# A change to a kernel

A Trainium2 kernel in Tile for eight cores. Each change is traced through the code before it is run; then its result is given, and at the end why.

## The inputs

From the reference program:

~~~python
D_MODEL = 2048
BATCH = 1
SEQ = 256
DEPTH = 2
NORM_EPS = 1e-6
MLSTM_HEADS = 8
MLSTM_DQK = D_MODEL // 16
MLSTM_DV = D_MODEL // 8
MLSTM_CHUNK = 64
SSD_D_INNER = D_MODEL
SSD_HEADDIM = 64
SSD_HEADS = SSD_D_INNER // SSD_HEADDIM
SSD_STATE = 128
SSD_GROUPS = 8
SSD_CONV = 4
SSD_CHUNK = 128
ATTN_HEADS = 16
ATTN_HEAD_DIM = D_MODEL // ATTN_HEADS
MOBA_BLOCK = 256
MOBA_TOPK = 3
MOBA_Q_CHUNK = 16
ROPE_THETA = 10000.0
D_FF = (8 * D_MODEL + 3 * 256 - 1) // (3 * 256) * 256
MLSTM_QK_W = MLSTM_HEADS * MLSTM_DQK
MLSTM_V_W = MLSTM_HEADS * MLSTM_DV
SSD_BC_W = SSD_GROUPS * SSD_STATE
SSD_XBC_W = SSD_D_INNER + 2 * SSD_BC_W
IN_SPLITS = (MLSTM_QK_W, MLSTM_QK_W, MLSTM_V_W, MLSTM_V_W, MLSTM_HEADS, MLSTM_HEADS,
             SSD_D_INNER, SSD_XBC_W, SSD_HEADS)
IN_COLS = sum(IN_SPLITS)
MIX_W = MLSTM_V_W + SSD_D_INNER
kernel_name = 'hybrid_mlstm_ssd_moba_block'
~~~

The reference program's inputs, by name, type and shape, before any split over the cores:

~~~text
x: bfloat16 [1, 256, 2048]
l0_norm_mix: bfloat16 [2048]
l0_w_in: bfloat16 [2048, 12336]
l0_mlstm_gate_bias: bfloat16 [16]
l0_mlstm_norm: bfloat16 [2048]
l0_ssd_conv_w: bfloat16 [4, 4096]
l0_ssd_conv_b: bfloat16 [4096]
l0_ssd_dt_bias: bfloat16 [32]
l0_ssd_a_log: bfloat16 [32]
l0_ssd_d: bfloat16 [32]
l0_ssd_norm: bfloat16 [2048]
l0_w_out: bfloat16 [4096, 2048]
l0_norm_ffn: bfloat16 [2048]
l0_ffn_gate: bfloat16 [2048, 5632]
l0_ffn_up: bfloat16 [2048, 5632]
l0_ffn_down: bfloat16 [5632, 2048]
l1_norm_mix: bfloat16 [2048]
l1_w_qkv: bfloat16 [2048, 6144]
l1_w_o: bfloat16 [2048, 2048]
l1_norm_ffn: bfloat16 [2048]
l1_ffn_gate: bfloat16 [2048, 5632]
l1_ffn_up: bfloat16 [2048, 5632]
l1_ffn_down: bfloat16 [5632, 2048]
final_norm: bfloat16 [2048]
~~~

## The kernel

This version passes the check below. Parts that the changes do not touch are left out, as marked.

~~~python
import numpy as np
import concourse.tile as tile
from concourse import mybir, bass
BF = mybir.dt.bfloat16
F32 = mybir.dt.float32
H16 = mybir.dt.float16
ALU = mybir.AluOpType
AF = mybir.ActivationFunctionType
AX = mybir.AxisListType
A8 = ("core_a", "core_b", "hbm")
EPS = 1e-6
HS = 2.0 ** -5
NEG = -1.0e30
GROUPS = [list(range(8))]
def input_shard_spec():
    col = (None, A8)
    return {
# ... lines 18 to 27 left out
        "l1_w_o": col,
# ... lines 29 to 42 left out
def kernel(tc, ins, outs):
    nc = tc.nc
    V, S, P, T, SP = nc.vector, nc.scalar, nc.gpsimd, nc.tensor, nc.sync
    pid = SP.partition_id()
# ... lines 47 to 49 left out
    with (
        tc.manual_schedule(engines={ET.PE, ET.Pool, ET.SP, ET.DVE, ET.Activation}),
        tc.sbuf_pool(name="wts", bufs=1) as wp,
        tc.sbuf_pool(name="cst", bufs=1) as cp,
        tc.sbuf_pool(name="xch", bufs=1) as xp,
        tc.sbuf_pool(name="wk", bufs=1) as wk,
        tc.psum_pool(name="acc", bufs=4) as pacc,
        tc.psum_pool(name="sm", bufs=4) as psm,
    ):
        def acc(shape, dt=F32, name="acc"):
            return pacc.tile(shape, dt, tag="acc", name=name)
        def sm(shape, dt=F32, name="sm"):
            return psm.tile(shape, dt, tag="sm", name=name)
        ident = cp.tile([128, 128], BF, name="ident")
        tri = cp.tile([128, 256], BF, name="tri")
        maskp = cp.tile([128, 2, 128], F32, name="maskp")
        maskb = cp.tile([128, 128], BF, name="maskb")
        ones = cp.tile([128, 128], BF, name="ones")
        onesf = cp.tile([128, 128], F32, name="onesf")
        identf = cp.tile([128, 128], F32, name="identf")
        identh = cp.tile([128, 128], H16, name="identh")
        mhalf = cp.tile([128, 2], F32, name="mhalf")
        P.memset(ident[:], 0.0)
        P.affine_select(out=ident[:], in_=ident[:], compare_op=ALU.not_equal, fill=1.0,
                        base=0, pattern=[[-1, 128]], channel_multiplier=1)
        V.memset(ones[:], 1.0)
        V.memset(onesf[:], 1.0)
        V.memset(mhalf[:], -0.5)
# ... lines 78 to 85 stand in the diff
            while n > 0 and paced[n - 1][1] <= left:
# ... lines 87 to 95 stand in the diff
                ld(t[:, k:k + 4], src[:, k:k + 4], us)
        x = ins["x"]
        stg = xp.tile([128, 6, 2048], BF, name="stg", tag="hb")
        xn = [stg[:, 0], stg[:, 1]]
        sqj, sqj2 = stg[:, 2], stg[:, 3]
        xT = stg[:, 4:6].bitcast(H16).rearrange("p a (k t) -> p (a k) t", t=256)
        s0 = xp.tile([128, 8256], BF, name="s0", tag="mx")
        cdg = s0[:, 0:2048].rearrange("p (i f) -> p i f", i=16)
        wg = s0[:, 2048:2816].rearrange("p (k f) -> p k f", k=16)
        gst = wk.tile([48, 128], BF, name="gst")
        win = ins["l0_w_in"].rearrange("(k p) c -> p k c", p=128)
        cw = ins["l0_ssd_conv_w"]
        cb = ins["l0_ssd_conv_b"]
        xcut = (0, 512, 1280, 2048)
        for c0, c1 in zip(xcut, xcut[1:]):
            SP.dma_start(out=xn[0][:, c0:c1], in_=x[0, 0:128, c0:c1])
            S.dma_start(out=xn[1][:, c0:c1], in_=x[0, 128:256, c0:c1])
            if c0 == 0:
                SP.dma_start(out=gst[0:16, :], in_=ins["l0_norm_mix"].rearrange("(k p) -> k p", p=128))
        warm = wk.tile([128, 2], F32, name="warm")
        S.activation(warm[:], mhalf[:], AF.Exp)
# ... lines 117 to 127 left out
        def ld_in(w, c0, n, step):
            for k in range(0, 16, step):
                SP.dma_start(out=w[:, k:k + step], in_=win[:, k:k + step, bass.ds(pid * n + c0, n)])
        ld_in(wxs, 8208, 256, 4)
        SP.dma_start(out=brow[:, 0:16], in_=ins["l0_mlstm_gate_bias"][:].unsqueeze(0))
        SP.dma_start(out=brow[:, 16:48], in_=ins["l0_ssd_dt_bias"][:].unsqueeze(0))
        SP.dma_start(out=brow[:, 48:52], in_=ins["l0_ssd_a_log"][:].unsqueeze(0))
        SP.dma_start(out=brow[:, 52:56], in_=ins["l0_ssd_d"][:].unsqueeze(0))
# ... lines 136 to 140 left out
        for i, nm in enumerate(gains):
            SP.dma_start(out=gst[36 + 2 * i:38 + 2 * i, :], in_=ins[nm].rearrange("(i p) -> i p", p=128))
# ... lines 143 to 146 left out
        for b in range(2):
            SP.dma_start(out=xo[:, b, :], in_=x[0, b * 128:(b + 1) * 128, bass.ds(pid * 256, 256)])
        rope = cp.tile([128, 2, 256], H16, name="rope")
        SP.dma_start(out=rope[:].rearrange("p c t -> p (c t)"), in_=rope_dram[:, :])
        wout = wp.tile([128, 32, 256], BF, name="wout")
        wov = ins["l0_w_out"].rearrange("(k p) c -> p k c", p=128)
# ... lines 153 to 156 left out
        def load_gu(l, c):
            c0, c1 = CH[c]
            t = wp.tile([128, 2, 16, c1 - c0], BF, name=f"gu{c}", tag=f"gu{c}")
            for i, nm in enumerate(("gate", "up")):
                src = ins[f"l{l}_ffn_{nm}"].rearrange("(k p) c -> p k c", p=128)[:, :, c0:c1]
                step = 4 - 2 * c
                for k in range(0, 16, step):
                    ld(t[:, i, k:k + step], src[:, k:k + step], 0.8 - 0.1 * c)
            gu[l, c] = t
        def load_down(l):
            d = ins[f"l{l}_ffn_down"].rearrange("(r q) c -> r q c", r=8)
            wdn = [wp.tile([128, 8, 256], BF, name=f"wdn{j}", tag=f"d{j}") for j in range(5)]
            wdh = wp.tile([128, 4, 256], BF, name="wdh", tag="dh")
            for j in range(5):
                for r in range(0, 8, 4):
                    ld(wdn[j][:, r:r + 4], d[r:r + 4, j * 128:(j + 1) * 128, :].rearrange("r p c -> p r c"))
            for u in range(2):
                ld(wdh[u * 64:(u + 1) * 64, :, :],
                   d.rearrange("(q u) n c -> u n q c", u=2)[u, 640:704, :, :], 0.4)
            return wdn, wdh
        load_gu(0, 0)
        load_gu(0, 1)
        def rstd_col(out, ss, mult, eps):
            n = ss.shape[-1]
            V.tensor_scalar(out=out, in0=ss, scalar1=mult, scalar2=eps, op0=ALU.mult, op1=ALU.add)
            P.tensor_tensor(out=out, in0=out, in1=mhalf[:, 0:n], op=ALU.pow)
        def diag(col):
            dg = wk.tile([128, 128], F32, name="dg", tag="dg", bufs=2)
            V.tensor_scalar(out=dg[:], in0=identf[:], scalar1=col, scalar2=None, op0=ALU.mult)
            return dg
        def rep_row(out_ps, col):
            T.matmul(out_ps, lhsT=onesf[:], rhs=diag(col)[:], start=True, stop=True)
        def rep2(name, cols):
            ps = sm([128, 256], name=name)
# ... lines 191 to 202 stand in the diff
        dgs = [wk.tile([128, 128], BF, name=f"dgs{b}") for b in range(2)]
        def square_sums(i):
            c = slice(xcut[i], xcut[i + 1])
            S.activation(sqj[:, c], xn[0][:, c], AF.Square, accum_out=ssq[:, i, 0:1])
            V.scalar_tensor_tensor(out=sqj2[:, c], in0=xn[1][:, c], scalar=1.0, in1=xn[1][:, c],
                                   op0=ALU.mult, op1=ALU.mult, accum_out=ssq[:, i, 1:2])
        square_sums(0)
        ppid = P.partition_id()
        P.dma_start(out=gst[16:24, :], in_=cw[:, bass.ds(ppid * 256, 256)].rearrange("j (i p) -> j i p", p=128))
        P.dma_start(out=gst[24:28, :], in_=cw[:, bass.ds(ppid * 128 + 2048, 128)])
        P.dma_start(out=gst[28:32, :], in_=cw[:, bass.ds(ppid * 128 + 3072, 128)])
        P.dma_start(out=gst[32:34, :], in_=cb[bass.ds(ppid * 256, 256)].rearrange("(i p) -> i p", p=128))
        P.dma_start(out=gst[34:35, :], in_=cb[bass.ds(ppid * 128 + 2048, 128)].unsqueeze(0))
        P.dma_start(out=gst[35:36, :], in_=cb[bass.ds(ppid * 128 + 3072, 128)].unsqueeze(0))
        rstd_col(sc0[:], ssq[:, 0, :], 1.0 / xcut[1], EPS)
        P.memset(tri[:], 1.0)
        P.affine_select(out=tri[:, 0:128], in_=tri[:, 0:128], compare_op=ALU.is_ge, fill=0.0,
                        base=0, pattern=[[1, 128]], channel_multiplier=-1)
        P.memset(maskp[:], 0.0)
        P.affine_select(out=maskp[:], in_=maskp[:], compare_op=ALU.is_ge, fill=NEG,
# ... lines 223 to 230 left out
        for b in range(2):
            V.tensor_tensor(out=dgs[b][:], in0=ident[:], in1=sc0b[:, b:b + 1].to_broadcast([128, 128]), op=ALU.mult)
        gp = sm([128, 48], BF, name="gp")
# ... lines 234 to 247 left out
        gps = [acc([128, 48], name=f"ps_g{b}") for b in range(2)]
# ... lines 249 to 251 left out
        for k in range(16):
            pt = (acc if k % 3 == 2 else sm)([128, 256], name="pt")
            for b in range(2):
                T.matmul(pt[:, b * 128:(b + 1) * 128], lhsT=xn[b][:, k * 128:(k + 1) * 128], rhs=dgs[b][:], start=True, stop=True)
            if k % 2 == 0:
                S.activation(xT[:, k, :], pt[:], AF.Copy, scale=gmix[:, k:k + 1])
            else:
                V.tensor_scalar(out=xT[:, k, :], in0=pt[:], scalar1=gmix[:, k:k + 1], scalar2=None, op0=ALU.mult)
# ... lines 260 to 271 left out
        bp = sm([128, 56], name="bp")
        T.matmul(bp[:], lhsT=ones[0:1, :], rhs=brow[:, 0:56], start=True, stop=True)
        V.tensor_copy(bsb[:], bp[:])
        V.tensor_tensor(out=rs0[:], in0=rs0[:], in1=rt0[:], op=ALU.mult)
# ... lines 276 to 280 left out
        def proj(w, c0, name, hooks=()):
            ps = acc([128, 256], name=name)
            for k in range(16):
                for n, f in hooks:
# ... lines 285 to 288 left out
        rr_dg = [diag(rs0[:, h:h + 1]) for h in range(2)]
        def rows_rr():
            ps = sm([128, 256], name="rrp")
            for h in range(2):
                T.matmul(ps[:, h * 128:(h + 1) * 128], lhsT=onesf[:], rhs=rr_dg[h][:], start=True, stop=True)
# ... lines 294 to 304 left out
        def gates():
# ... lines 306 to 311 left out
            V.tensor_scalar(out=yg[:, :, 0:1], in0=g48[:, :, bass.ds(vpid + 8, 1)], scalar1=-1.0, scalar2=None, op0=ALU.mult)
            V.tensor_copy(yg[:, :, 1:5], g48[:, :, bass.ds(vpid * 4 + 16, 4)])
# ... lines 314 to 319 left out
            V.tensor_copy(icol[:], g48[:, :, bass.ds(vpid, 1)].rearrange("p b o -> p (b o)"))
# ... lines 321 to 337 left out
        def conv_in(i, ps):
            xpads[i] = wk.tile([128, 260], H16, name="xpad", tag="xpad", bufs=2)
            V.memset(xpads[i][:, 0:3], 0.0)
            V.tensor_tensor(out=xpads[i][:, 3:259], in0=ps[:], in1=rr[:], op=ALU.mult)
        def conv(i):
            cps = sm([128, 256], name="cps")
            for j in range(4):
                T.matmul(cps[:], lhsT=cdg[:, i * 4 + j, :], rhs=xpads[i][:, j:j + 256], start=(j == 0), stop=(j == 3))
            th = wk.tile([128, 256], F32, name="th", tag="t256", bufs=6)
            ca = wk.tile([128, 256], F32, name="ca", tag="t256", bufs=6)
# ... lines 348 to 355 left out
        def cum_cols():
            ncp = sm([128, 2, 5], name="ncp")
# ... lines 358 to 365 left out
        def bc(i, b, r):
            return hl[i][:, b, r:r + 1].to_broadcast([128, 128])
        def cum_rows(ps, r, extra_i=False):
            ops = []
            for i in range(2):
                ops.append((ps[:, 0:256], bc(i, 0, r), tri[:, 0:256]))
            for i in range(2):
                ops.append((ps[:, 128:256], bc(i, 1, r), tri[:, 0:128]))
            if extra_i:
                for b in range(2):
                    for i in range(2):
                        ops.append((ps[:, b * 128:(b + 1) * 128], bc(i, b, 5), ident[:]))
            run(ops)
# ... lines 379 to 381 left out
        def decay(q, Q, col):
            em = wk.tile([128, 2, 128], F32, name="em", tag="t256", bufs=6)
# ... lines 384 to 387 left out
        def ssd_decay(r):
            rp = sm([128, 256], name="rp")
# ... lines 390 to 392 left out
        def mlstm_decay():
            ap_ = sm([128, 256], name="ap_")
# ... lines 395 to 401 left out
            junk = wk.tile([128, 128], F32, name="junk", tag="t256", bufs=6)
# ... lines 403 to 408 left out
        def z_out(j, ps):
            zz = wk.tile([128, 256], F32, name="zz", tag="t256", bufs=6)
            t1 = wk.tile([128, 256], F32, name="t1", tag="t256", bufs=6)
# ... lines 412 to 415 left out
        def ssd_x():
            for b in range(2):
                tp = sm([128, 256], H16, name="tp")
                for i in range(2):
                    T.transpose(tp[:, i * 128:(i + 1) * 128], cvo[:, i, b * 128:(b + 1) * 128], identh[:])
                V.tensor_tensor(out=xd[:, b, :].rearrange("p (r c) -> p r c", r=4), in0=tp[:].rearrange("p (r c) -> p r c", r=4),
                                in1=spl[:, b, 1:5].unsqueeze(2).to_broadcast([128, 4, 64]), op=ALU.mult)
        def ssd_g():
            cbp = sm([128, 384], name="cbp")
# ... lines 425 to 430 left out
        qT = wk.tile([128, 256], H16, name="qT", tag="pe", bufs=2)
        kT = wk.tile([128, 256], H16, name="kT", tag="pe", bufs=2)
        def mlstm_g():
            qkp = sm([128, 384], name="qkp")
# ... lines 435 to 439 left out
        sqy = wk.tile([128, 2, 256], H16, name="sqy", tag="sq", bufs=2)
        def ssd_y():
            yp = acc([128, 2, 256], name="yp")
# ... lines 443 to 454 left out
        def sq_sums(sq, name):
            ps = sm([128, 2], name=name)
# ... lines 457 to 466 left out
        sqm = wk.tile([128, 2, 256], H16, name="sqm", tag="sq", bufs=2)
# ... lines 468 to 470 left out
        def y_out(cc):
# ... lines 472 to 475 left out
            inc = cc.remote_dma_broadcast_einops(mxy, yT[:].rearrange("p j t -> p (j t)"),
                                                 remote_sem=cc.sems[2], repeat="R p f -> S p R f")
            cc.wait_inc(cc.sems[2], inc, acquire=[mxy])
        def m_num():
            nump = acc([128, 2, 256], name="nump")
# ... lines 481 to 483 left out
            stp = sm([128, 4], name="stp")
# ... lines 485 to 498 left out
        def o_tanh(h, ps):
            t = slice(h * 128, (h + 1) * 128)
            t1 = wk.tile([128, 2, 128], F32, name="t1", tag="t256", bufs=6)
            V.tensor_tensor(out=t1[:], in0=ps[:], in1=rr[:, t].unsqueeze(1).to_broadcast([128, 2, 128]), op=ALU.mult)
            S.activation(t1[:], t1[:], AF.Tanh, scale=0.5)
            return t1
        def o_gate(h, t1):
            t = slice(h * 128, (h + 1) * 128)
            V.scalar_tensor_tensor(out=hq[:, :, t], in0=t1[:], scalar=1.0, in1=hq[:, :, t], op0=ALU.add, op1=ALU.mult)
        def m_out(dg):
            rmp = sm([128, 256], name="rmp")
            for h in range(2):
                t = slice(h * 128, (h + 1) * 128)
                T.matmul(rmp[:, t], lhsT=onesf[:], rhs=dg[h][:], start=True, stop=True)
            return rmp
        def m_send(cc, h, rmp):
            t = slice(h * 128, (h + 1) * 128)
            V.tensor_tensor(out=hm[:, h], in0=hq[:, :, t], in1=rmp[:, t].unsqueeze(1).to_broadcast([128, 2, 128]), op=ALU.mult)
            inc = cc.remote_dma_broadcast_einops(mxh[:, h], hm[:, h].rearrange("p j t -> p (j t)"),
                                                 remote_sem=cc.sems[h], repeat="R p f -> S p R f")
            cc.wait_inc(cc.sems[h], inc, acquire=[mxh[:, h]])
        def xres_in():
            for j in range(2):
                tp = sm([128, 256], BF, name="tp")
# ... lines 523 to 549 left out
        V.tensor_tensor(out=qT[:], in0=p[:], in1=rr[:], op=ALU.mult)
# ... lines 551 to 555 left out
        V.tensor_tensor(out=kT[:], in0=p[:], in1=rr[:], op=ALU.mult)
        down = {}
        def add_part(ps, mul=1.0):
            V.scalar_tensor_tensor(out=xres[:], in0=ps, scalar=mul, in1=xres[:], op0=ALU.mult, op1=ALU.add)
        def scaled(h, ps, out, gofs, mul=1.0):
            t = slice(h * 128, (h + 1) * 128)
            sq = wk.tile([128, 2, 128], BF, name="sqx", tag="sqx", bufs=2)
# ... lines 563 to 568 left out
        def put_sum(pay, sq, h):
            st = sm([128, 1], name="st")
            for o in range(2):
                T.matmul(st[:], lhsT=sq[:, o, :], rhs=ones[:, 0:1], start=(o == 0), stop=(o == 1))
            V.tensor_scalar(out=pay[:, 128:129], in0=st[:], scalar1=rsq[:, h:h + 1], scalar2=None, op0=ALU.mult)
        rsq = wk.tile([128, 2], F32, name="rsq")
        def set_rsq(h):
            V.scalar_tensor_tensor(out=rsq[:, h:h + 1], in0=rtcol[:, h:h + 1], scalar=1.0 / 256, in1=rtcol[:, h:h + 1],
                                   op0=ALU.mult, op1=ALU.mult)
        def rstd_gathered(rs, buf, h):
            e = wk.tile([128, 1], F32, name="e", tag="e", bufs=2)
            V.tensor_scalar(out=e[:], in0=rsq[:, h:h + 1], scalar1=256.0 * EPS, scalar2=None, op0=ALU.mult)
            V.reduce_sum(rs[:], buf[1][:, h, :, 128:129], axis=AX.XY)
            V.scalar_tensor_tensor(out=rs[:], in0=rs[:], scalar=1.0 / 8, in1=e[:], op0=ALU.mult, op1=ALU.add)
            P.tensor_tensor(out=rs[:], in0=rs[:], in1=mhalf[:, 0:1], op=ALU.pow)
        def finish_half(cc, sem, buf, h, ps, gofs, mul=1.0):
            pay = wk.tile([128, 129], F32, name="pay", tag="pay", bufs=2)
            sq = scaled(h, ps, pay[:].bitcast(H16), gofs, mul)
            def send():
                put_sum(pay, sq, h)
                inc = cc.remote_dma_broadcast_einops(buf[1][:, h], pay[:], remote_sem=sem, repeat="R p f -> S p R f")
                cc.wait_inc(sem, inc, acquire=[buf[1][:, h]])
            return send
        def stats_col(buf, h):
# ... lines 593 to 608 stand in the diff
                return buf[0][:, :, r, j * 128:(j + 1) * 128]
# ... lines 610 to 615 stand in the diff
                self.half = half[:, 0:2048].bitcast(BF).rearrange("p (k c) -> p k c", k=16)
                self.ps = {}
                self.rrf = wk.tile([128, 256], F32, name="rrf", tag="rr")
# ... lines 619 to 625 stand in the diff
                o = (j if j < 2 else j - 2) * 128
                t = slice(0, 256) if h is None else slice(h * 128, (h + 1) * 128)
                if j == 5:
                    lhs = [(ps[:, 0, t], lambda k: self.half[:, k, :])]
                else:
                    lhs = [(ps[:, wi, t], lambda k, wi=wi: w[:, wi, k, o:o + 128]) for wi in range(2)]
                for wi, (out, lt) in enumerate(lhs):
                    for k in range(16):
                        if wi == 0 and k == at and hook is not None:
                            hook()
                        T.matmul(out, lhsT=lt(k), rhs=xk(self.buf, k, h), start=(k == 0), stop=(k == 15))
            def out(self, cc, hb, j):
                n = 128 if j < 5 else 64
                ps, rrf = self.ps.pop(j), self.rrf
                gg = wk.tile([128, 256], F32, name="gg", tag="t256", bufs=6)
                th = wk.tile([128, 256], F32, name="thf", tag="t256", bufs=6)
                uu = wk.tile([128, 256], F32, name="uu", tag="t256", bufs=6)
                hh = wk.tile([128, 256], H16, name="hh", tag="hh", bufs=3)
                V.scalar_tensor_tensor(out=gg[0:n], in0=ps[0:n, 0, :], scalar=0.5, in1=rrf[0:n], op0=ALU.mult, op1=ALU.mult)
                S.activation(th[0:n], gg[0:n], AF.Tanh)
# ... lines 646 to 675 stand in the diff
                run([(ps[:, o, :], down[self.l][0][0][:, r, o * 128:(o + 1) * 128], self.hb[:, 0, r, :])
                     for o in range(2) for r in range(8)])
# ... lines 678 to 692 stand in the diff
        mxh = mx[:, 4096:8192].rearrange("p (h r f) -> p h r f", h=2, r=8)
        v_sb = wk.tile([128, 2, 256], H16, name="v_sb", tag="v")
        xg_ = xp.tile([128, 4128], H16, name="xg", tag="xg")
        xg = views(xg_[:])
        with tc.collective(replica_groups=GROUPS, shared_outs=[mx[:], xg_[:]], sems=5) as cc:
            for b in range(2):
                ps = acc([128, 256], name="ps_v")
                for k in range(16):
                    if (b, k) == (1, 6):
                        mlstm_g()
                    if (b, k) == (1, 0):
                        xres_in()
                        set_rsq(0)
                        set_rsq(1)
                    if (b, k) == (0, 15):
                        y_stats()
                    if (b, k) == (1, 14):
                        y_out(cc)
                    T.matmul(ps[:], lhsT=xT[:, k, b * 128:(b + 1) * 128], rhs=wv[:, k, :], start=(k == 0), stop=(k == 15))
                S.activation(v_sb[:, b, :], ps[:], AF.Copy, scale=rs0[:, b:b + 1])
            ops = []
            for h in range(2):
                ps = acc([128, 2, 128], name="p_o")
                ops.append(ps)
                for j in range(2):
                    for k in range(16):
                        if (h, j, k) == (0, 0, 4):
                            m_num()
                        if (h, j, k) == (0, 1, 6):
                            m_stats()
                        if (h, j, k) == (1, 0, 12):
                            rmp = m_out(dg)
                        T.matmul(ps[:, j, :], lhsT=wo_[:, k, j * 128:(j + 1) * 128], rhs=xT[:, k, h * 128:(h + 1) * 128],
                                 start=(k == 0), stop=(k == 15))
                if h == 0:
                    t1 = o_tanh(0, ps)
                    dg = [diag(rm[:, i:i + 1]) for i in range(2)]
                    o_gate(0, t1)
            m_send(cc, 0, rmp)
            o_gate(1, o_tanh(1, ps))
            m_send(cc, 1, rmp)
# ... lines 734 to 743 stand in the diff
                ps = acc([128, 2, 128], name="wo")
                ops = []
                for o in range(2):
                    for k in range(16):
                        r, j = divmod(k, 2)
                        ops.append((ps[:, o, :], wout[:, 16 + k, o * 128:(o + 1) * 128], mxy[:, r, j * 256 + h * 128:j * 256 + (h + 1) * 128]))
                for o in range(2):
                    for k in range(16):
                        r, j = divmod(k, 2)
                        ops.append((ps[:, o, :], wout[:, k, o * 128:(o + 1) * 128], mxh[:, h, r, j * 128:(j + 1) * 128]))
                run(ops, send, 15)
                send = finish_half(cc, cc.sems[3 + h], xg, h, ps, 40)
            f0 = Ffn(0, xg, xp.tile([128, 8256], H16, name="mx0", tag="mx"))
# ... lines 757 to 775 stand in the diff
                ps = acc([128, 128], name="p_qk")
                for k in range(16):
                    for n, f in hooks:
                        if n == hd * 16 + k:
                            f()
                    T.matmul(ps[:], lhsT=w[:, k, hd * 128:(hd + 1) * 128], rhs=xk(xg1, k, h), start=(k == 0), stop=(k == 15))
                qk_out(i, h, hd, ps)
        def qk_out(i, h, hd, ps):
            t = slice(h * 128, (h + 1) * 128)
            raw = wk.tile([128, 128], H16, name="raw", tag="t256", bufs=6)
            rot = wk.tile([128, 128], H16, name="rot", tag="t256", bufs=6)
            t1 = wk.tile([128, 128], H16, name="t1r", tag="t256", bufs=6)
            S.copy(raw[:], ps[:])
            tab = cs_ if i == 0 else rope
            V.tensor_tensor(out=t1[:], in0=raw[:], in1=tab[:, 0, t], op=ALU.mult)
            V.tensor_tensor(out=rot[0:64], in0=raw[64:128], in1=tab[64:128, 1, t], op=ALU.mult)
            V.tensor_tensor(out=rot[64:128], in0=raw[0:64], in1=tab[0:64, 1, t], op=ALU.mult)
            V.tensor_tensor(out=qk[:, i, hd, t], in0=t1[:], in1=rot[:], op=ALU.add)
        def v_mm(b, hooks=()):
            ps = acc([128, 256], name="p_va")
            for k in range(16):
                for n, f in hooks:
                    if n == k:
                        f()
                T.matmul(ps[:], lhsT=xk(xg1, k, b), rhs=wqkv[2][:, k, :], start=(k == 0), stop=(k == 15))
            S.activation(va[:, b, :], ps[:], AF.Copy, scale=cols[b][0][:])
        def scores(b, hd):
            n = 128 * (b + 1)
            if hd == 0:
                pe[b] = wk.tile([128, 2, 256], H16, name="pe", tag="pe", bufs=2)
                lsum[b] = [wk.tile([128, 1], F32, name=f"lc{i}", tag=f"lc{i}", bufs=2) for i in range(2)]
            sp_ = sm([128, 256], name="sp_")
            T.matmul(sp_[:, 0:n], lhsT=qk[:, 1, hd, b * 128:(b + 1) * 128], rhs=qk[:, 0, hd, 0:n], start=True, stop=False)
            T.matmul(sp_[:, b * 128:n], lhsT=ident[:], rhs=maskb[:], start=False, stop=True)
            mxc = wk.tile([128, 1], F32, name="mxc", tag="mxc", bufs=4)
            V.reduce_max(mxc[:], sp_[:, 0:n], axis=AX.X)
            V.tensor_scalar(out=mxc[:], in0=mxc[:], scalar1=qscale[b][:], scalar2=-1.0, op0=ALU.mult, op1=ALU.mult)
            S.activation(pe[b][:, hd, 0:n], sp_[:, 0:n], AF.Exp, scale=qscale[b][:], bias=mxc[:], accum_out=lsum[b][hd][:])
        def norm(b, hd):
            n, l = 128 * (b + 1), lsum[b][hd]
            V.reciprocal(l[:], l[:])
            V.tensor_scalar(out=pe[b][:, hd, 0:n], in0=pe[b][:, hd, 0:n], scalar1=l[:], scalar2=None, op0=ALU.mult)
        def probs_t(b):
            n = 128 * (b + 1)
            pt[b] = wk.tile([128, 2, 256], H16, name="pts", tag="sq", bufs=2)
            for hd in range(2):
                tp = sm([128, 256], H16, name="tpp")
                for s in range(b + 1):
                    T.transpose(tp[:, s * 128:(s + 1) * 128], pe[b][:, hd, s * 128:(s + 1) * 128], identh[:])
                V.tensor_copy(pt[b][:, hd, 0:n], tp[:, 0:n])
        def pv_send(b):
            ao = sm([128, 2, 128], name="ao")
            apay = wk.tile([128, 2, 128], H16, name="apay", tag="hh", bufs=3)
            for hd in range(2):
                for s in range(b + 1):
                    T.matmul(ao[:, hd, :], lhsT=va[:, s, hd * 128:(hd + 1) * 128], rhs=pt[b][:, hd, s * 128:(s + 1) * 128],
                             start=(s == 0), stop=(s == b))
            S.copy(apay[:], ao[:])
            inc = cc.remote_dma_broadcast_einops(at[:, b], apay[:].rearrange("p j t -> p (j t)"), remote_sem=cc.sems[b], repeat="R p f -> S p R f")
            cc.wait_inc(cc.sems[b], inc, acquire=[at[:, b]])
        def wo1_mm(h, hooks=()):
            ps = acc([128, 2, 128], name="wo1")
            run([(ps[:, o, :], wo1[:, k, o * 128:(o + 1) * 128], at[:, h, k // 2, (k % 2) * 128:(k % 2 + 1) * 128])
                 for o in range(2) for k in range(16)], hooks=hooks)
            sends[h] = finish_half(cc, cc.sems[2 + h], xg2, h, ps, 44)
        sends = {}
        xg1_ = xp.tile([128, 4128], H16, name="xg1", tag="xg")
# ... lines 843 to 854 stand in the diff
        at = mx1[:, 0:4096].rearrange("p (h r f) -> p h r f", h=2, r=8)
# ... lines 856 to 882 stand in the diff
        def finish_out(cc, h, ps, gofs, mul):
            pay = wk.tile([128, 129], F32, name="payo", tag="pay", bufs=2)
            xs_ = wk.tile([128, 256], H16, name="xs_", tag="xs_", bufs=2)
            sq = scaled(h, ps, xs_, gofs, mul)
            def send():
                put_sum(pay, sq, h)
                tp = sm([128, 256], H16, name="tpo")
                for o in range(2):
                    T.transpose(tp[:, o * 128:(o + 1) * 128], xs_[:, o * 128:(o + 1) * 128], identh[:])
                S.copy(pay[:].bitcast(H16)[:, 0:256], tp[:])
                inc = cc.remote_dma_broadcast_einops(fx[1][:, h], pay[:], remote_sem=cc.sems[h], repeat="R p f -> S p R f")
                cc.wait_inc(cc.sems[h], inc, acquire=[fx[1][:, h]])
            return send
# ... lines 896 to 902 stand in the diff
            ot = oth[:, h]
            V.tensor_scalar(out=ot[:, 0:6, :], in0=fx[0][:, h, 0:6, 0:256], scalar1=rs[:], scalar2=None, op0=ALU.mult)
            S.activation(ot[:, 6:8, :], fx[0][:, h, 6:8, 0:256], AF.Copy, scale=rs[:])
            for eng, c in ((SP, slice(0, 6)), (S, slice(6, 8))):
                eng.dma_start(out=outs[0][0, h * 128:(h + 1) * 128, c.start * 256:c.stop * 256],
                              in_=ot[:, c, :].rearrange("p r c -> p (r c)"))
~~~

## The check

Each version is built for the chip and then run in the instruction-level simulator with its race detector on. The run must end, and the outputs must be finite and agree with the reference within bounds. A version can fail by a data race, a semaphore race, a deadlock, NaN or inf, wrong values, a read of memory that it has not written, or a refusal by the build. The simulator fills memory that was never written with NaN and refuses most reads of bytes that still belong to an earlier tile. Tile gives a tile its slot at its first write; tiles of one tag take their slots in the order in which the code first writes them, while other ready work may be reordered; a deadlock over slots is found when the kernel is built. The race detector takes semaphore waits and drains, with what follows from them, as order. Queue order serves between TensorE's matmuls and transposes, except in the row-tile case below; on another engine it does not order a compute instruction's write after an earlier compute instruction's read, whatever the distance. It also counts as data races, when nothing orders them, two engines on one PSUM bank and 32-partition quadrant, reads included; two matmuls from different row tiles of one tiling mode into one bank and quadrant; and two Pool instructions in which different Q7 cores both read or both write the same 16 partitions, the cores being counted from each operand's start partition. A wait on an engine's compute instruction covers its earlier compute instructions. Most reads of SBUF or PSUM bytes last written under another tensor's name are refused, padding included.

## Change 1, to the kernel above

~~~diff
--- before.py
+++ after.py
@@ -78,8 +78,12 @@
         wps = acc([128, 512], name="wps")
         for _ in range(11):
             T.matmul(wps[:], lhsT=ones[:], rhs=ones[:].unsqueeze(1).to_broadcast([128, 4, 128]), start=True, stop=True)
+        def after(i, j):
+            tc.add_manual_dep(i.ins, j.ins.name, mybir.DependencyInfo(mybir.DependencyClass.Sync, mybir.DependencyReason.DATA),
+                              reason="pace")
         paced = []
         budget = 2.5
+        gate = []
         def ld(out, in_, us=0.8):
             i = SP.dma_start(out=out, in_=in_)
             left, n = budget - us, len(paced)
@@ -87,9 +91,9 @@
                 n -= 1
                 left -= paced[n][1]
             if n > 0:
-                tc.add_manual_dep(i.ins, paced[n - 1][0].ins.name,
-                                  mybir.DependencyInfo(mybir.DependencyClass.Sync, mybir.DependencyReason.DATA),
-                                  reason="pace")
+                after(i, paced[n - 1][0])
+            while gate:
+                after(i, gate.pop())
             paced.append((i, us))
         def ldk(t, src, us=0.8):
             for k in range(0, 16, 4):
@@ -191,12 +195,12 @@
             for b in range(2):
                 rep_row(ps[:, b * 128:(b + 1) * 128], cols[:, b:b + 1])
             return ps
-        def run(ops, hook=None, at=0, hooks=(), first=True, last=True):
+        def run(ops, hook=None, at=0, hooks=()):
             for n, (o, l, r) in enumerate(ops):
                 for i, f in ((at, hook),) + tuple(hooks):
                     if n == i and f is not None:
                         f()
-                T.matmul(o, lhsT=l, rhs=r, start=(first and n == 0), stop=(last and n == len(ops) - 1), skip_group_check=True)
+                T.matmul(o, lhsT=l, rhs=r, start=(n == 0), stop=(n == len(ops) - 1), skip_group_check=True)
         ssq = wk.tile([128, 3, 2], F32, name="ssq")
         sc0 = wk.tile([128, 2], F32, name="sc0")
         sc0b = wk.tile([128, 2], BF, name="sc0b")
@@ -593,16 +597,16 @@
             rs = wk.tile([128, 1], F32, name="rsx", tag=f"rsx{h}", bufs=2)
             rstd_gathered(rs, buf, h)
             return rs, diag(rs[:])
-        def stats_rows(h, rs, dg, first=None):
-            t = slice(h * 128, (h + 1) * 128)
+        def stats_rows(h, rs, dg):
             ps = sm([128, 128], name="rrh")
             T.matmul(ps[:], lhsT=onesf[:], rhs=dg[:], start=True, stop=True)
-            if first is not None:
-                first(ps)
+            new_scale(h, rs, ps)
+            return ps
+        def new_scale(h, rs, ps):
+            t = slice(h * 128, (h + 1) * 128)
             V.tensor_tensor(out=rtrow[:, t], in0=rtrow[:, t], in1=ps[:], op=ALU.mult)
             V.tensor_tensor(out=rtcol[:, h:h + 1], in0=rtcol[:, h:h + 1], in1=rs[:], op=ALU.mult)
             set_rsq(h)
-            return ps
         def xk(buf, k, h=None):
             r, j = divmod(k, 2)
             if h is None:
@@ -610,6 +614,7 @@
             return buf[0][:, h, r, j * 128:(j + 1) * 128]
         def views(flat):
             return [v.rearrange("p (h r f) -> p h r f", h=2, r=8) for v in (flat, flat.bitcast(F32))]
+        ORDER = (0, 1, 2, 3, 5, 4)
         class Ffn:
             def __init__(self, l, buf, half):
                 self.l, self.buf = l, buf
@@ -619,7 +624,7 @@
             def stats(self, h):
                 ps = stats_rows(h, *stats_col(self.buf, h))
                 S.copy(self.rrf[:, h * 128:(h + 1) * 128], ps[:])
-            def mm(self, j, h=None, hook=None, at=12):
+            def mm(self, j, h=None, hook=None, at=18):
                 if j not in self.ps:
                     self.ps[j] = acc([128, 2, 256], name="gu")
                 ps, w = self.ps[j], gu[self.l, j > 1]
@@ -646,30 +651,31 @@
                 up, ru = (ps[:, 1, :], rrf[:]) if j < 5 else (ps[64:128, 0, :], rrf[64:128])
                 V.scalar_tensor_tensor(out=uu[0:n], in0=up, scalar=HS, in1=ru, op0=ALU.mult, op1=ALU.mult)
                 V.scalar_tensor_tensor(out=gg[0:n], in0=th[0:n], scalar=1.0, in1=gg[0:n], op0=ALU.add, op1=ALU.mult)
-                V.tensor_tensor(out=hh[0:n], in0=gg[0:n], in1=uu[0:n], op=ALU.mult)
+                ready = V.tensor_tensor(out=hh[0:n], in0=gg[0:n], in1=uu[0:n], op=ALU.mult)
                 if n == 64:
                     S.copy(hh[64:128], hh[0:64])
                 inc = cc.remote_dma_broadcast_einops(hb[:, j], hh[:], remote_sem=cc.sems[j], repeat="R p f -> S p R f")
                 cc.wait_inc(cc.sems[j], inc, acquire=[hb[:, j]])
+                return ready
             def merge(self):
                 w = gu[self.l, 1]
                 for i in range(2):
                     V.tensor_copy(self.half[:, :, i * 64:(i + 1) * 64], w[:, i, :, 384:448])
-            def rest(self, early, load_next):
+            def rest(self, early, loads=None):
                 hb = xp.tile([128, 6, 8, 256], H16, name="hb", tag="hb")
                 self.mm(0, 1)
                 self.stats(1)
                 with tc.collective(replica_groups=GROUPS, shared_outs=[hb[:]], sems=6) as cc:
-                    for j in range(6):
+                    for j in ORDER:
                         if 0 < j < early:
                             self.mm(j, 1)
                         elif j >= early:
                             self.mm(j)
-                        self.out(cc, hb, j)
+                        ready = self.out(cc, hb, j)
                         if j == 2:
                             self.merge()
-                        if load_next and j in (1, 5):
-                            load_gu(self.l + 1, j // 5)
+                    if loads:
+                        loads(ready)
                 self.hb = hb
             def down_both(self):
                 ps = acc([128, 2, 256], name="dn")
@@ -678,15 +684,14 @@
                 add_part(ps[:], 1.0 / HS)
                 h5 = self.hb[64:128, 5].rearrange("p (q u) t -> p q u t", u=2)
                 V.tensor_copy(h5[:, :, 0, :], h5[:, :, 1, :])
-            def down_half(self, h, part=(0, 72), ps=None, hook=None):
+            def down_half(self, h, hook=None, at=15):
                 wdn, wdh = down[self.l]
                 hb, t = self.hb, slice(h * 128, (h + 1) * 128)
-                if ps is None:
-                    ps = acc([128, 2, 128], name="dnh")
+                ps = acc([128, 2, 128], name="dnh")
                 ops = [(ps[:, o, :], wdn[j][:, r, o * 128:(o + 1) * 128], hb[:, j, r, t])
                        for j in range(1, 5) for o in range(2) for r in range(8)]
-                ops += [(ps[:, o, :], wdh[:, q, o * 128:(o + 1) * 128], hb[:, 5, 2 * q, t]) for o in range(2) for q in range(4)]
-                run(ops[slice(*part)], hook, 15, first=part[0] == 0, last=part[1] == 72)
+                ops[48:48] = [(ps[:, o, :], wdh[:, q, o * 128:(o + 1) * 128], hb[:, 5, 2 * q, t]) for o in range(2) for q in range(4)]
+                run(ops, hook, at)
                 return ps
         mx = xp.tile([128, 8256], H16, name="mx", tag="mx")
         mxy = mx[:, 0:4096].rearrange("p (r f) -> p r f", r=8)
@@ -734,10 +739,14 @@
             down[0] = load_down(0)
             wqkv = [wp.tile([128, 16, 256], BF, name=f"wqkv{i}", tag=t) for i, t in enumerate(("wc", "wb", "wd"))]
             wqv = ins["l1_w_qkv"].rearrange("(k p) c -> p k c", p=128)
-            for i in (1, 0, 2):
-                ldk(wqkv[i], wqv[:, :, bass.ds(pid * 256 + i * 2048, 256)])
             wo1 = wp.tile([128, 16, 256], BF, name="wo1", tag="wa")
-            ldk(wo1, ins["l1_w_o"].rearrange("(k p) c -> p k c", p=128))
+            def loads1(ready):
+                gate.append(ready)
+                for i in (1, 0, 2):
+                    ldk(wqkv[i], wqv[:, :, bass.ds(pid * 256 + i * 2048, 256)])
+                ldk(wo1, ins["l1_w_o"].rearrange("(k p) c -> p k c", p=128))
+                load_gu(1, 0)
+                load_gu(1, 1)
             send = None
             for h in range(2):
                 t = slice(h * 128, (h + 1) * 128)
@@ -757,19 +766,22 @@
             f0.mm(0, 0, send)
         f0.mm(1, 0)
         f0.stats(0)
-        f0.rest(2, True)
+        f0.rest(2, loads1)
         cs_ = wk.tile([128, 2, 256], H16, name="cs_", tag="sz")
         qk = wk.tile([128, 2, 2, 256], H16, name="qk", tag="og")
         va = wk.tile([128, 2, 256], H16, name="va", tag="v")
         sc = float(128 ** -0.5)
-        qscale, cols, pe, pt, lsum = {}, {}, {}, {}, {}
+        qscale, cols, pe, pt, lsum, rowps = {}, {}, {}, {}, {}, {}
         def rope_rows(h):
             t = slice(h * 128, (h + 1) * 128)
-            rs, dg = cols[h]
+            ps = rowps[h] = sm([128, 128], name="rrh")
+            T.matmul(ps[:], lhsT=onesf[:], rhs=cols[h][1][:], start=True, stop=True)
+            V.tensor_tensor(out=cs_[:, :, t], in0=rope[:, :, t], in1=ps[:].unsqueeze(1).to_broadcast([128, 2, 128]), op=ALU.mult)
+        def rope_rest(h):
+            rs = cols[h][0]
             qscale[h] = wk.tile([128, 1], F32, name="qsc", tag="qsc", bufs=2)
             V.tensor_scalar(out=qscale[h][:], in0=rs[:], scalar1=sc, scalar2=None, op0=ALU.mult)
-            stats_rows(h, rs, dg, lambda ps: V.tensor_tensor(
-                out=cs_[:, :, t], in0=rope[:, :, t], in1=ps[:].unsqueeze(1).to_broadcast([128, 2, 128]), op=ALU.mult))
+            new_scale(h, rs, rowps[h])
         def qk_mm(i, h, hooks=()):
             w = wqkv[1 - i]
             for hd in range(2):
@@ -843,12 +855,10 @@
         xg1 = views(xg1_[:])
         with tc.collective(replica_groups=GROUPS, shared_outs=[xg1_[:]], sems=2) as cc:
             f0.down_both()
-            send = finish_half(cc, cc.sems[0], xg1, 0, f0.down_half(0), 42, 1.0 / HS)
-            ps = f0.down_half(1, (0, 44), hook=send)
+            sendA = finish_half(cc, cc.sems[0], xg1, 0, f0.down_half(0), 42, 1.0 / HS)
+            sendB = finish_half(cc, cc.sems[1], xg1, 1, f0.down_half(1, hook=sendA, at=22), 42, 1.0 / HS)
+            qk_mm(1, 0, [(22, sendB)])
             cols[0] = stats_col(xg1, 0)
-            qk_mm(1, 0)
-            send = finish_half(cc, cc.sems[1], xg1, 1, f0.down_half(1, (44, 72), ps), 42, 1.0 / HS)
-            qk_mm(0, 0, [(1, lambda: rope_rows(0)), (14, send)])
         budget = 2.2
         down[1] = load_down(1)
         mx1 = xp.tile([128, 8256], H16, name="mx1", tag="mx")
@@ -856,27 +866,31 @@
         xg2 = views(mx1[:, 4096:8224])
         with tc.collective(replica_groups=GROUPS, shared_outs=[at, mx1[:, 4096:8224]], sems=4) as cc:
             f1 = Ffn(1, xg2, mx1)
-            def exps(b):
-                return lambda: (scores(b, 0), scores(b, 1))
-            def norms(b):
-                return lambda: (norm(b, 0), norm(b, 1))
             def stats_b():
-                cols[1] = stats_col(xg1, 1)
-            v_mm(0, [(6, lambda: scores(0, 0)), (11, lambda: scores(0, 1))])
+                rs = wk.tile([128, 1], F32, name="rsx", tag="rsx1", bufs=2)
+                rstd_gathered(rs, xg1, 1)
+                norm(0, 0)
+                norm(0, 1)
+                cols[1] = rs, diag(rs[:])
+            def norm_b():
+                norm(1, 0)
+                norm(1, 1)
+            qk_mm(0, 0, [(12, lambda: rope_rows(0))])
+            rope_rest(0)
+            v_mm(0, [(3, lambda: scores(0, 0)), (9, lambda: scores(0, 1))])
             stats_b()
-            norm(0, 0)
-            norm(0, 1)
-            qk_mm(0, 1, [(10, lambda: rope_rows(1)), (14, lambda: probs_t(0)), (24, lambda: pv_send(0))])
+            qk_mm(0, 1, [(6, lambda: probs_t(0)), (9, lambda: rope_rows(1)), (13, lambda: pv_send(0))])
+            rope_rest(1)
             qk_mm(1, 1)
-            v_mm(1, [(5, lambda: scores(1, 0)), (9, lambda: wo1_mm(0, [(4, lambda: scores(1, 1)), (10, norms(1))])),
-                     (15, lambda: sends[0]())])
-            probs_t(1)
+            wo1_mm(0, [(2, lambda: scores(1, 0)), (16, lambda: scores(1, 1))])
+            v_mm(1, [(1, norm_b), (11, lambda: sends[0]()), (14, lambda: probs_t(1))])
             pv_send(1)
             f1.mm(0, 0)
+            f1.stats(0)
             wo1_mm(1)
             f1.mm(1, 0, hook=sends[1])
-        f1.stats(0)
-        f1.rest(2, False)
+            f1.mm(2, 0)
+        f1.rest(3)
         fx_ = xp.tile([128, 4128], H16, name="fx", tag="mx")
         fx = views(fx_[:])
         oth = xp.tile([128, 2, 8, 256], BF, name="oth", tag="xg")
@@ -896,7 +910,7 @@
         with tc.collective(replica_groups=GROUPS, shared_outs=[fx_[:]], sems=2) as cc:
             f1.down_both()
             send = finish_out(cc, 0, f1.down_half(0), 46, 1.0 / HS)
-            finish_out(cc, 1, f1.down_half(1, hook=send), 46, 1.0 / HS)()
+            finish_out(cc, 1, f1.down_half(1, hook=send, at=22), 46, 1.0 / HS)()
         for h in range(2):
             rs = wk.tile([128, 1], F32, name="rsf", tag="rsf", bufs=2)
             rstd_gathered(rs, fx, h)
~~~

### Trace

1. Hunks in order.
- 78/87: `after(i, j)` adds a Sync edge; the list `gate` is drained by the next `ld`. Touches the SP load order only.
- 191: `run` loses `first` and `last`. Touches start/stop flags of PSUM groups.
- 593: `stats_rows` split, with `new_scale` writing `rtrow`, `rtcol`, `rsq`.
- 610: `ORDER = (0, 1, 2, 3, 5, 4)`.
- 619: the default of `Ffn.mm` goes from `at=12` to `at=18`.
- 646: `out` returns `ready`; `rest` walks `ORDER` and calls `loads(ready)` at the end. Touches tags gu0, gu1, wa, wb, wc, wd and `cc.sems[j]`.
- 678: `down_half` is one group of 72 ops, with the `wdh` part inserted at 48.
- 734/757: the `wqkv` and `wo1` loads move into `loads1`; `rope_rows` is split into `rope_rows` and `rope_rest`, with `rowps` in tag sm.
- 843/856: the xg1 exchange and the attention stage are reordered; `f1.mm(2, 0)` comes early and `f1.rest(3)` follows.
- 896: `at=22` for the last half.

2. `after` and `gate`. The edge `after(i, gate.pop())` uses `i.ins` and `j.ins.name`, as the old call did. `gate` gets `ready`, the value of `V.tensor_tensor(out=hh[0:n], ...)`. For ORDER the last trip is j=4, so the first `wqkv` load waits for that multiply. Can the multiply wait on the load? It needs `ps`, `rrf` and `th` of layer 0, none of them written by `loads1`. No cycle is printed here.

3. `run` flags. The first op has start=True and the others False; all outputs of a group sit in one bank. The Trainium skill's PSUM page says that a first matmul clears the bits of the whole bank over the quadrants it writes, and that a later write onto a clear bit overwrites. In `down_half`, op 0 writes o=0 and op 8 writes o=1 first; the o=1 columns overwrite, then add. The list has 4·2·8 = 64 ops plus 8, which is 72. The slice at 48 puts the `wdh` ops after j=1..3 and before j=4, matching the arrival order 5, 4. All 72 still run once.

4. Hooks passed to `run`. `down_half(1, hook=sendA, at=22)`: n runs 0..71, so n=22 occurs and `sendA` runs once. `run(ops, send, 15)` in the w_out stage has 64 ops; at h=0 `send` is None, at h=1 it is the half-0 send, fired at n=15. In `wo1_mm(0, ...)` there are 32 ops and hooks 2 and 16, both reached. `qk_mm(1, 0, [(22, sendB)])` tests `n == hd * 16 + k`, range 0..31; 22 is hd=1, k=6, reached. `v_mm` hooks 1, 3, 9, 11 and 14 are all below 16.

5. Hooks passed to `Ffn.mm`. The body is unchanged:
`for wi, (out, lt) in enumerate(lhs): for k in range(16): if wi == 0 and k == at and hook is not None: hook()`.
With the default now 18, does any trip satisfy it? First trip: wi=0, k=0, 0 ≠ 18. Middle: wi=0, k=12, 12 ≠ 18. Last of wi=0: k=15 ≠ 18. For wi=1 the first clause is false. A count over both operands would make 18 the third matmul of wi=1, but `k` restarts and `wi == 0` is required. So no hook given to `mm` with the default is ever called.

6. Which calls rely on it? `f0.mm(0, 0, send)` binds j=0, h=0, hook=send and leaves `at` at 18. That `send` is `finish_half(cc, cc.sems[3 + h], xg, h, ps, 40)` for h=1. Likewise `f1.mm(1, 0, hook=sends[1])` carries half 1 of xg2. Neither name is called elsewhere: after the loop `send` appears only in that `f0.mm`, and `sends[0]()` is the only direct call in the attention stage.

7. What is lost for xg half 1? Inside `send` are `put_sum(pay, sq, h)`, `cc.remote_dma_broadcast_einops(buf[1][:, h], pay[:], ...)` and `cc.wait_inc(sem, inc, acquire=[buf[1][:, h]])`. All three disappear for h=1, so `cc.sems[4]` gets neither increment nor wait. That removes both sides of a pair: no engine waits on it for ever, and no stray increment remains. Every core runs the same code, so no peer sends these bytes either.

8. First reader of those bytes. `xg_ = xp.tile([128, 4128], H16, name="xg", tag="xg")` is written only through the two sends; half 0 arrives at sem 3. `f0.mm(0, 0, send)`, `f0.mm(1, 0)` and `f0.stats(0)` read half 0, which has landed. Then `f0.rest` begins with `self.mm(0, 1)`: `xk(self.buf, k, 1)` reads `buf[0][:, 1, r, j*128:...]`, columns 2064 to 4127 of `xg_`, as rhs. No printed line writes these under the name xg. `self.stats(1)` then reads `buf[1][:, 1, :, 128:129]`, also unwritten. Whether an earlier tile used tag xg is in left-out lines; either way the bytes are never-written memory or another tile's data.

9. Could it stop sooner? The builder might object to a shared output that is never fully acquired; the printed lines and the Trainium skill do not say. Nothing printed shows a slot cycle: `pay` and `sq` for h=1 are written by `scaled`, lose their readers and can be released.

10. Remaining places, briefly. `acc` slots near f1, in write order: wo1(0), v_mm(1), f1 mm 0, wo1(1), mm 1, mm 2. Slots 1 and 2 return after `scaled` and the `va` copy, both written before. mm 3 takes the slot of wo1(1), mm 5 that of `out(0)`, mm 4 that of `out(1)`; each is released in time. `f1.rest(3)` runs mm(1, 1) and mm(2, 1), then whole j from 3, consistent with the early mm(2, 0).

11. `rowps`: `rope_rows` holds one sm slot until `rope_rest`. For h=1 only `ao` is first written in between, so 4 slots suffice. `new_scale` keeps `rtrow` and `rtcol` updated once per half. `merge` at j=2 precedes both `mm(5)` and the moved `load_gu(1, 1)`; `mm(4)` is traced before `loads`, so Tile holds the load behind it.

12. Weighing. The dead hook is certain on every schedule and met at `f0.mm(0, 1)`, before any layer-1 code. The forecast is a read of xg half 1 that nobody wrote. If such a read were let through, NaN would follow from the filled memory, which makes E the second choice. The second dead hook, for xg2, would come later.

Verdict before the run: it reads memory that it has not written, or goes out of bounds (chance of passing: 3 in 100).

### Result

The version read memory that it had not written, or went out of bounds.

~~~text
concourse.bass_interp.WorkerFailure: Worker process crashed during simulation: 1 (exit code 1), 2 (exit code 1), 3 (exit code 1), 4 (exit code 1), 5 (exit code 1), 6 (exit code 1), 7 (exit code 1), 8 (exit code 1)
Worker 1 raised RuntimeError: Attempt to read data for sbuf tensor xg_782 (id: 109) accessed memory that's uninitialized
(The other workers' errors are in this exception's `raised`, and on stderr.)
~~~

## Trying a fix

Steps 5 to 8 hold: the unreadable tensor `xg_782` is `xg_`, whose half 1 is never sent because `at=18` exceeds each operand's `k`. The repair counts matmuls over both operands, which keeps 18 and also restores `sends[1]` for xg2.

~~~diff
--- before.py
+++ after.py
@@ -637,5 +637,5 @@
                 for wi, (out, lt) in enumerate(lhs):
                     for k in range(16):
-                        if wi == 0 and k == at and hook is not None:
+                        if wi * 16 + k == at and hook is not None:
                             hook()
                         T.matmul(out, lhsT=lt(k), rhs=xk(self.buf, k, h), start=(k == 0), stop=(k == 15))
~~~

The count runs 0 to 31 for j below 5, so 18 is met once, at wi=1, k=2, and both hooked calls have j=0 or j=1. Each send is then traced before its half is read by `mm(0, 1)`. The send's `sm` tile lies outside the `acc` group, so its matmuls disturb no open sum. The remaining risk is a fault in the reordered attention stage, never reached before; its slot counts in steps 10 and 11 look sound. Chance of passing: 85 in 100.

The patched version passed the check.

The pass confirms that 18 counted over both operands reaches both hooks; the patched version was not run on a chip. It cures the fault, gives up no part of the change and adds no order beyond that of the sends. No run tested the other hunks alone. The try's "Steps 5 to 8 hold" is too wide: step 6 misses a later `send`. With `j == 5`, whose one operand gives 16 matmuls, a default hook would still be lost; no printed call passes one.

## Why change 1 failed

A hook in an unrolled Python loop exists in the kernel only if some trip meets its index; the code shows this, and the refusal comes from the message. Before the change `at=12` lay within `range(16)`. Losing a `wait_inc` together with its send leaves no hang. A chip would be harmed: the matmuls would consume whatever the unsent half held (not run).

The trace in hindsight. Step 5 decided it by running `k` from 0 to 15 against 18; steps 7 and 8 followed the lost send to its first reader.

One side remark is false. Step 6: "after the loop `send` appears only in that `f0.mm`". The name is bound again by `send = finish_out(...)` and passed as `hook=send, at=22`; that is another closure, so the half-1 send is still lost.

On the doubt in step 8, the message calls the bytes uninitialized, which speaks for never-written memory; it does not say whether left-out lines used tag xg earlier. It also answers step 9: the build went through. The second dead hook of step 6, for xg2, follows from the same condition, though the failing run stopped before showing it; the patched version reaches that hook too.

To carry over. When a change moves a hook's trigger index in an unrolled loop, compare the new index with the loop's range for every call that takes the default, and check whether the index counts one inner loop or all of them. If the hook carries both a send and its `wait_inc`, a missed trigger can show not as a hang but, where nothing else has written those bytes, at the first read of the receiving buffer.
